# A change to a kernel

A Trainium2 kernel in raw Bass. Each change is traced through the code before it is run; then its result is given, and at the end why.

## The inputs

From the reference program:

~~~python
D_MODEL = 1024
BATCH = 1
SEQ = 512
DEPTH = 1
DEC_BATCH = 8
DEC_SEQ = 1
PAST_LEN = 2048
PAGE_SIZE = 128
N_META = 16
GLA_HEADS = 4
GLA_DK = 64
GLA_DV = 128
GLA_LOWRANK = 16
GLA_GATE_TAU = 16.0
GLA_CHUNK = 64
SWA_HEADS = 8
SWA_KV_HEADS = 2
SWA_HEAD_DIM = 64
SWA_GROUP = SWA_HEADS // SWA_KV_HEADS
WINDOW = 128
SWA_BLOCK = 128
NUM_BUCKETS = 32
MAX_DISTANCE = 128
N_EXPERTS = 32
TOP_K = 4
D_FF = 1024
SWIGLU_ALPHA = 1.702
SWIGLU_LIMIT = 7.0
MOE_BLOCK = 128
RMS_EPS = 1e-6
GLA_QK = GLA_HEADS * GLA_DK
GLA_V = GLA_HEADS * GLA_DV
SWA_Q = SWA_HEADS * SWA_HEAD_DIM
SWA_KV = SWA_KV_HEADS * SWA_HEAD_DIM
MIX_WIDTH = GLA_V + SWA_Q
IN_SIZES = (GLA_QK, GLA_QK, GLA_V, GLA_V, GLA_LOWRANK, SWA_Q, SWA_KV, SWA_KV)
D_IN = GLA_QK * 2 + GLA_V * 2 + GLA_LOWRANK + SWA_Q + SWA_KV * 2
kernel_name = "hymba_gla_swa_sink_moe_step"
_drawn_inputs = setup_inputs
def setup_inputs(seed: int = 0) -> dict:
    key = jax.random.key(seed)
    ks = iter(jax.random.split(key, 32))
    f32 = jnp.float32
    def nrm(shape, scale=1.0):
        return jax.random.normal(next(ks), shape, f32) * scale
    def gain(shape):
        return 1.0 + nrm(shape, 0.1)
    return {
        "x_prompt": nrm((BATCH, SEQ, D_MODEL)),
        "x_sample": nrm((DEC_BATCH, DEC_SEQ, D_MODEL)),
        "state_gla": nrm((DEPTH, DEC_BATCH, GLA_HEADS, GLA_DK, GLA_DV)),
        "cache_swa_k": nrm((DEPTH, DEC_BATCH, WINDOW, SWA_KV_HEADS, SWA_HEAD_DIM)),
        "cache_swa_v": nrm((DEPTH, DEC_BATCH, WINDOW, SWA_KV_HEADS, SWA_HEAD_DIM)),
        "meta_tokens": nrm((N_META, D_MODEL)),
        "rel_bias_table": nrm((NUM_BUCKETS, SWA_HEADS), 0.5),
        "g_mix": gain((DEPTH, D_MODEL)),
        "w_in": nrm((DEPTH, D_MODEL, D_IN), D_MODEL ** -0.5),
        "w_a_up": nrm((DEPTH, GLA_LOWRANK, GLA_QK), GLA_LOWRANK ** -0.5),
        "b_a": nrm((DEPTH, GLA_QK), 0.1),
        "g_gla_out": gain((DEPTH, GLA_DV)),
        "g_swa_out": gain((DEPTH, SWA_Q)),
        "attn_sinks": nrm((DEPTH, SWA_HEADS), 0.5),
        "w_out": nrm((DEPTH, MIX_WIDTH, D_MODEL), MIX_WIDTH ** -0.5),
        "g_ffn": gain((DEPTH, D_MODEL)),
        "w_router": nrm((DEPTH, D_MODEL, N_EXPERTS), D_MODEL ** -0.5),
        "b_router": nrm((DEPTH, N_EXPERTS), 0.01),
        "w_up": nrm((DEPTH, N_EXPERTS, D_MODEL, 2 * D_FF), D_MODEL ** -0.5),
        "b_up": nrm((DEPTH, N_EXPERTS, 2 * D_FF), 0.01),
        "w_down": nrm((DEPTH, N_EXPERTS, D_FF, D_MODEL), D_FF ** -0.5),
        "b_down": nrm((DEPTH, N_EXPERTS, D_MODEL), 0.01),
        "g_final": gain((D_MODEL,)),
    }
def setup_inputs(seed=0):
    import zlib
    import numpy as np
    out = dict(_drawn_inputs(seed))
    spreads = {}
    factors = {'attn_sinks': 8.0, 'b_up': 8.0, 'b_down': 8.0}
    for name, (base, spread) in spreads.items():
        noise = np.random.default_rng([zlib.crc32(name.encode()), seed]).standard_normal(out[name].shape)
        drawn = base * np.exp(spread * noise) if base else spread * noise
        out[name] = jnp.asarray(drawn.astype(out[name].dtype))
    for name, factor in factors.items():
        out[name] = (out[name] * factor).astype(out[name].dtype)
    return out
~~~

## The kernel

This version passes the check below. Parts that the changes do not touch are left out, as marked.

~~~python
import math
from contextlib import ExitStack
import concourse.bass as bass
from concourse import mybir
F32 = mybir.dt.float32
F32R = mybir.dt.float32r
BF16 = mybir.dt.bfloat16
I32 = mybir.dt.int32
U32 = mybir.dt.uint32
ALU = mybir.AluOpType
ACT = mybir.ActivationFunctionType
AX = mybir.AxisListType.X
P = 128
D = 1024
KT = D // P
SEQ, META, NS = 512, 16, 8
SMALL = META + NS
PT = SEQ // P
NTILE = PT + 1
T = SMALL + SEQ
HALF = T // 2
TOK = SEQ + NS
# ... lines 23 to 37 left out
EARLY_TILES = PT
# ... lines 39 to 44 left out
UPU, DNU = 8, 4
UPB = UPU + DNU
# ... lines 47 to 50 left out
def moe_layer(nc, x_prompt, x_sample, state_gla, cache_k, cache_v, meta, bias_tab, g_mix, w_in, w_a_up, b_a,
              g_gla, g_swa, sinks, w_out, g_ffn, w_router, b_router, w_up, b_up, w_down, b_down, g_final,
              bucket_hot, y_p, y_s, st_p, ck_p, cv_p, st_s, ck_s, cv_s):
    xn_dram = nc.dram_tensor("expert_inputs", (TOK, D), F32, kind="Internal").ap()
    slot_dram = nc.dram_tensor("slot_outputs", (TOK * TOPK, D), F32, kind="Internal").ap()
    xn_halves = xn_dram.rearrange("t (h x) -> (t h) x", h=2)
    slot_halves = slot_dram.rearrange("s (h x) -> (s h) x", h=2)
    skew_dram = nc.dram_tensor("bias_rows", (P, QH * 3 * P), F32, kind="Internal").ap()
    rows = [SMALL] + [P] * PT
    cols = [(0, SMALL)] + [(SMALL + P * i, SMALL + P * (i + 1)) for i in range(PT)]
    with ExitStack() as ctx:
# ... lines 62 to 103 left out
        xT = R("xT", [P, UPU, SUB])
# ... lines 105 to 112 left out
        xT_first = R("xT_first", [P, UPU, SUB])
# ... lines 114 to 131 left out
        S = Region(spare_at, R.at)
# ... lines 133 to 139 left out
        T_UNITS = [None] + [(SLOT[DNU + 2 * i], SLOT[DNU + 2 * i + 1]) for i in range(PT)]
# ... lines 141 to 164 left out
        B = Region(gla0 + 3 * 2 * T * 4, R.at)
# ... lines 166 to 174 left out
        B = Region(R.at, R.at + NS * 2 * DV * 4)
# ... lines 176 to 192 left out
        before = R("before", [P, P], BF16)
# ... lines 194 to 206 left out
        B = Region(SPL0, SPL0 + KT * T * 4)
        a_gla = B("a_gla", [P, GH, P])
        B.at += UPU * SUB * 4
# ... lines 210 to 212 left out
        B = Region(gla0, gla0 + 3 * 2 * T * 4)
# ... lines 214 to 217 left out
        B = Region(RAW0, w_ab_end)
        w_out_sb = B("w_out_sb", [P, KT, D])
        xr = B("xr", [P, D])
        B = Region(w_c0, x_at)
# ... lines 222 to 231 left out
        B = Region(x_at + D * 4, SPL0)
# ... lines 233 to 245 left out
        B = Region(tables_at, SPL0 + KT * T * 4)
# ... lines 247 to 261 left out
        zeros = B("zeros", [P, 2 * P])
# ... lines 263 to 265 left out
        ps = ctx.enter_context(nc.psum_tensor("ps", [P, 8, 512], F32))
# ... lines 267 to 274 left out
        consts, flanks, scan_set = sem("consts"), sem("flanks"), sem("scan_set")
# ... lines 276 to 298 left out
        slots_cleared, CLEARED = ld_tables, 4 * 16
# ... lines 300 to 304 left out
        hit_ready, list_psum, idx_ready, gathered = sem("hit_ready"), sem("list_psum"), sem("idx_ready"), sem("gathered")
        dests_made, lists_psum, lists_ready = sem("dests_made"), sem("lists_psum"), sem("lists_ready")
        y_free, x_held = sem("y_free"), sem("x_held")
        xT_ready, x0_psum = sem("xT_ready"), sem("x0_psum")
# ... lines 309 to 318 left out
        def bc(ap, axis, shape):
            return ap.unsqueeze(axis).to_broadcast(list(shape))
# ... lines 321 to 327 left out
        NROWP = 2 + 3 * PT
# ... lines 329 to 344 left out
        NCONST = 16 + 2 * NTILE
# ... lines 346 to 370 left out
        def _(pool):
            own = Own(pool, pool_own)
            made = Own(pool, consts)
# ... lines 374 to 399 left out
            assert made.n == NCONST - 2 * NTILE - 7
            for t in range(NTILE):
                first = SEQ - META if t == 0 else P * (t - 1)
# ... lines 403 to 407 left out
            made.do(pool.iota(slot_value[:, 0], pattern=[[2, TOPK]], base=2 * TOPK * (SEQ - META) + 1, channel_multiplier=2 * TOPK,
                              allow_small_or_imprecise_dtypes=True))
            made.do(pool.iota(slot_value[:, 1:NTILE], pattern=[[2 * TOPK * P, PT], [2, TOPK]], base=1, channel_multiplier=2 * TOPK,
# ... lines 411 to 420 left out
            made.do(pool.memset(zeros[:], 0.0))
# ... lines 422 to 428 left out
            pool.wait_ge(slots_cleared, CLEARED)
            last_row = pool.to_reg(2 * TOK - 1)
            last_out = pool.to_reg(2 * TOK * TOPK - 1)
            def gather(b, o=None):
# ... lines 433 to 441 left out
                pool.indirect_dma_start(x_rows[:], None, xn_halves,
                                        bass.IndirectOffsetOnAxis(ap=row_idx[:, 0:1], axis=0),
                                        bounds_check=last_row, oob_is_err=False).then_inc(gathered, 16)
# ... lines 445 to 459 left out
            pool.wait_ge(slots_cleared, CLEARED)
# ... lines 461 to 477 left out
        def _(sp):
            def load_up(e, j, cond):
                src = w_up[0, column(e)].rearrange("a (p c) n -> c p (a n)", c=UPU)[j]
# ... lines 481 to 485 left out
            def load_down(e, j, cond):
                src = w_down[0, column(e)].rearrange("a (p c r) n -> c p (a r n)", c=DNU, r=2)[j]
                if cond is None:
                    sp.dma_start(raw[:, SLOT[UPU + j], :], src).then_inc(landed[UPU + j], 16)
                else:
                    sp.sem_inc(weights_asked, 1)
                    sp.dma_start(raw[:, SLOT[UPU + j], :], src, cond=cond).then_inc(landed[UPU + j], 16)
            for j in range(UPU):
# ... lines 494 to 496 left out
            for i in range(PT):
# ... lines 498 to 502 left out
                half = slice(HF * (q // 2), HF * (q // 2) + HF)
                sp.dma_start(b_stage[quad, 0:2, :], b_up[0].rearrange("e (a n) -> e a n", a=2)[:, :, half]).then_inc(ld_biases, 16)
                sp.dma_start(b_stage[quad, 2, :], b_down[0][:, half]).then_inc(ld_biases, 16)
            sp.dma_start(states[:], state_gla[0].rearrange("b (r h) k v -> (h k) b r v", h=2)).then_inc(ld_sample, 16)
            sp.wait_ge(hT_psum, 2 * NTILE)
            for src, dst in ((cache_k, k_s), (cache_v, v_s)):
                for j0, j1 in ((0, WIN - 16), (WIN - 16, WIN - 1)):
                    sp.dma_start(dst[j0:j1, :, :], src[0, :, j0 + 1:j1 + 1].rearrange("b j g d -> j b (g d)")).then_inc(ld_sample, 16)
            sp.wait_ge(colp_psum, NCOLP)
            sp.dma_start(xr[0:META, :], meta).then_inc(ld_xr, 16)
            sp.dma_start(xr[META:SMALL, :], x_sample.rearrange("b s d -> (b s) d")).then_inc(ld_xr, 16)
            sp.wait_ge(sv_copied, 1)
            sp.dma_start(v_s[WIN - 1:WIN, :, :], sv[META:SMALL, 0, :]).then_inc(ld_new_rows, 16)
            sp.wait_ge(rowsT_copied, 1)
            sp.dma_start(k_s[WIN - 1:WIN, :, :], sk_rows_s[META:SMALL, :]).then_inc(ld_new_rows, 16)
            sp.dma_start(ck_p[0, 0].rearrange("j g d -> j (g d)"), ck_rows[:]).then_inc(outputs, 16)
            sp.wait_ge(outer_psum, NS // 2)
            sp.dma_start(w_out_sb[:], w_out[0].rearrange("(k p) n -> p k n", p=P)).then_inc(ld_wout, 16)
            sp.wait_ge(ld_sample, LOADED_SAMPLE)
            sp.wait_ge(ld_new_rows, 32)
            sp.dma_start(ck_s[0].rearrange("b j g d -> j b (g d)"), k_s[:]).then_inc(caches_stored, 16)
            sp.dma_start(cv_s[0].rearrange("b j g d -> j b (g d)"), v_s[:]).then_inc(caches_stored, 16)
            sp.wait_ge(s_state_made, NS)
            sp.dma_start(st_s[0].rearrange("b (r h) k v -> (h k) b r v", h=2), states[:]).then_inc(outputs, 16)
            sp.wait_ge(s_o_copied, 1)
            for g in range(KVH):
                for hh in range(4):
                    h = 4 * g + hh
                    sp.dma_start(mix_small[META:SMALL, D // 2 + HD * h:D // 2 + HD * h + HD],
                                 o_s[h:h + 1, :, HD * g:HD * g + HD]).then_inc(o_moved, 16)
            sp.wait_ge(s_pv_psum, 1)
            sp.wait_ge(caches_stored, 32)
            sp.wait_ge(skew_written, 16)
            skewed = bass.AP(tensor=skew_dram.tensor, offset=P - 1, ap=[[QH * 3 * P - 1, P], [3 * P, QH], [1, 2 * P]])
            sp.dma_start(bias_sb[:], skewed).then_inc(skew_read, 16)
# ... lines 538 to 543 stand in the diff
            sp.dma_start(st_p[0, 0].rearrange("(r h) k v -> (h k) r v", h=2), gla_state[:, 8]).then_inc(outputs, 16)
            for t in range(NTILE):
                n, lo = (NS, META) if t == 0 else (P, 0)
                first = SEQ if t == 0 else P * (t - 1)
                if t == PT:
                    sp.wait_ge(mixT_psum, 2)
                    sp.wait_ge(outputs, 4 * 16)
                    load_up(0, 0, None)
                    load_up(0, 1, None)
                    sp.wait_ge(max_ready, PT)
                    load_up(0, 2, None)
                    sp.wait_ge(pv_psum, PT)
                    load_up(0, 3, None)
                    sp.wait_ge(mixT_psum, 2 * NTILE)
                    load_up(0, 4, None)
                    sp.wait_ge(out_psum, NTILE)
                    for j in range(5, UPU):
                        load_up(0, j, None)
                sp.wait_ge(h2_ready, t + 1)
                if t == PT:
                    sp.wait_ge(slots_cleared, CLEARED)
                sp.dma_start(xn_dram[first:first + n, :], h2[lo:lo + n, :]).then_inc(h2_stored, 16)
                if t < PT:
                    sp.dma_start(xr[:], x_prompt[0, P * t:P * t + P, :]).then_inc(ld_xr, 16)
            sp.wait_ge(h2_stored, 16 * NTILE)
# ... lines 569 to 576 stand in the diff
            sp.dma_start(g_final_bc[:], g_final.rearrange("(a n) -> a n", a=1).to_broadcast([P, D])).then_inc(ld_gfinal, 16)
            with sp.Fori(2, nb) as b:
                e_up, new_up = expert(sp, b), is_new(sp, b)
                e_dn, new_dn = expert(sp, b - 1), is_new(sp, b - 1)
                for j in range(UPU):
                    sp.wait_ge(up_used, UPU * b + (j + 1 - UPU))
                    load_up(e_up, j, new_up)
                for j in range(DNU):
                    sp.wait_ge(dn_used, DNU * b + (j + 1))
                    load_down(e_dn, j, new_dn)
            def load_small():
                for i in range(2):
                    sp.dma_start(t_small[SUB * i:SUB * i + NS * TOPK, :],
                                 slot_dram[TOPK * SEQ:TOPK * (SEQ + NS), HF * i:HF * i + HF]).then_inc(t_loaded[0], 16)
            def load_last_down(e, j):
                src = w_down[0, column(e)].rearrange("a (p c r) n -> c p (a r n)", c=DNU, r=2)[j]
                sp.wait_ge(up_used, UPU * sent + (UPU + j + 1))
                sp.dma_start(raw[:, LAST_DOWN[j], :], src).then_inc(last_down_landed[j], 16)
            def unit_is_free(j):
                if j < UPU:
                    sp.wait_ge(up_used, UPU * sent + (UPU + j + 1))
                else:
                    sp.wait_ge(dn_used, DNU * nb + (j - UPU + 1))
            def load_slots(t):
                token = P * (t - 1)
                slots = slot_dram[TOPK * token:TOPK * (token + P), :].rearrange("(p k) n -> p k n", k=TOPK)
                unit_is_free(DNU + 2 * (t - 1))
                sp.dma_start(slot_pair(t, 0), slots[:, 0:2, :]).then_inc(t_loaded[t], 16)
                unit_is_free(DNU + 2 * (t - 1) + 1)
                sp.dma_start(slot_pair(t, 1), slots[:, 2:4, :]).then_inc(t_rest_loaded[t], 16)
            sent = sent_blocks(sp)
            e_dn = expert(sp, nb - 1)
            for j in range(DNU):
                load_last_down(e_dn, j)
            sp.wait_ge(scattered, 16 * sent)
# ... lines 612 to 614 left out
            parts = [(NS, META, SEQ)] + [(P, 0, P * i) for i in range(PT)]
# ... lines 616 to 621 left out
        def _(act):
# ... lines 623 to 713 left out
            take_gate(1)
            take_sv(1)
            for hf in range(2):
                act.wait_ge(ksT_psum, hf + 1)
                act.activation(kT_s[:, 4 * hf:4 * hf + 4, :], ps[:, hf, :].rearrange("p (b j) -> p b j", b=4),
                               ACT.Copy).then_inc(ksT_copied, 1)
            act.wait_ge(s_shifted, 1)
            act.activation(p_s[:], p_s[:], ACT.Exp).then_inc(s_exp, 1)
            act.activation(small_s[:, 2, :], small_s[:, 1, :], ACT.Exp).then_inc(s_exp, 1)
            for t in range(2, NTILE):
                take_gv(t)
                take_gate(t)
                take_sv(t)
                if t == 3:
                    roots(0)
            def softmax(t):
                act.wait_ge(max_ready, t)
                w0 = P - META if t == 1 else 0
                for h in range(QH):
                    act.activation(probs[:, h, w0:2 * P], probs[:, h, w0:2 * P], ACT.Exp, bias=soft[:, 1, h:h + 1],
                                   accum_out=soft[:, 2, h:h + 1]).then_inc(exp_done, 1)
                act.activation(soft[:, 3, :], soft[:, 3, :], ACT.Exp).then_inc(exp_done, 1)
            def move_pT(t):
                for q in range(4):
                    g, part = q // 2, q % 2
                    n = META if t == 1 and part == 0 else P
                    act.wait_ge(pT_psum, 4 * (t - 1) + q + 1)
                    act.activation(pT[0:n, q, :, :], ps[0:n, 4 + part, :].rearrange("p (h q) -> p h q", h=4),
                                   ACT.Copy).then_inc(pT_copied, 1)
            def take_small():
                act.wait_ge(out_psum, 1)
                for i in range(4):
                    act.activation(h2[0:SMALL, 256 * i:256 * i + 256], ps[QUAD[i], 6, 0:256], ACT.Copy).then_inc(small_out, 1)
            def clear_slots():
# ... lines 748 to 755 stand in the diff
                act.activation(norm[0:r, 25:26], norm[0:r, 24:25], ACT.Sqrt).then_inc(x2_root, 1)
            def finish(t):
                r = rows[t]
                for hf in range(2):
                    act.wait_ge(h2T_psum, 2 * t + hf + 1)
                    act.activation(mixT[:, 4 * hf:4 * hf + 4, 0:r],
                                   ps[:, 4 + hf, :].rearrange("p (k q) -> p k q", k=4)[:, :, 0:r], ACT.Copy).then_inc(h2T_ready, 1)
                act.wait_ge(part_psum, t + 1)
                act.wait_ge(ld_small, LOADED_SMALL)
                act.activation(lg_parts[:, 0:r], ps[:, 7, 0:r], ACT.Identity, bias=b_col[:]).then_inc(part_copied, 1)
                act.wait_ge(top_ready, t + 1)
                act.activation(norm[0:r, 32:36], top_v[0:r, 0:TOPK], ACT.Exp, bias=norm[0:r, 40:41],
                               accum_out=norm[0:r, 41:42]).then_inc(gate_exp, 1)
            def seed_up(b, banks):
                act.wait_ge(up_staged, b + 1)
                act.activation(ps[:, banks[0], :], bias_up[:, 0, :], ACT.Copy)
                act.activation(ps[:, banks[1], :], bias_up[:, 1, :], ACT.Copy).then_inc(up_seeded, 1)
            def take_turned(b, dst):
                for a in range(2):
                    act.wait_ge(x0_psum, 2 * b + a + 1)
                    for h in range(2):
                        act.activation(dst[SUB * h:SUB * h + SUB, 4 * a:4 * a + 4], turned(b, a, h), ACT.Copy).then_inc(xT_ready, 4)
            for t in range(NTILE):
                if t < PT:
                    softmax(t + 1)
                if t == 0:
                    take_small()
                    clear_slots()
                    move_pT(1)
                if t == PT:
                    act.wait_ge(banks_written, 2)
                    seed_up(0, FIRST_BANKS)
                    take_turned(0, xT_first)
                x2_rms(t)
                if 0 < t < PT:
                    move_pT(t + 1)
                if t < PT:
# ... lines 793 to 799 left out
            def hold(b):
                act.wait_ge(gathered, 16 * b + 16)
                act.wait_ge(xT_ready, 16 * b)
# ... lines 803 to 818 left out
            act.wait_ge(up_used, 2 * UPU)
# ... lines 820 to 853 left out
        def _(dve):
# ... lines 855 to 868 left out
            def take_hT(t):
                a, z = cols[t]
                for hf in range(2):
                    dve.wait_ge(hT_psum, 2 * t + hf + 1)
                    dve.tensor_tensor(hT[:, 4 * hf:4 * hf + 4, a:z],
                                      ps[:, 4 + (2 * t + hf) % 4, :].rearrange("p (k q) -> p k q", k=4)[:, :, 0:z - a],
                                      bc(g_mixT[:, 4 * hf:4 * hf + 4], 2, [P, 4, z - a]), ALU.mult).then_inc(hT_ready, 1)
# ... lines 876 to 902 left out
            for r in range(2):
# ... lines 904 to 906 left out
                step(dve.tensor_tensor(ks[:, r, SMALL:T].rearrange("p (c s) -> p c s", s=CHUNK),
                                       d[:, :, CHUNK - 1:CHUNK].to_broadcast([P, SEQ // CHUNK, CHUNK]), d, ALU.subtract))
# ... lines 909 to 922 left out
            dve.wait_ge(consts, NCONST)
# ... lines 924 to 971 left out
            do(dve.tensor_tensor(p_s[:], ps[0:QH, 2:4, :].rearrange("p a (b j) -> p (a b) j", b=4),
                                 bc(bias_s[:], 1, [QH, NS, WIN]), ALU.add))
# ... lines 974 to 976 left out
            step(dve.tensor_tensor(p_s[:], p_s[:], bc(small_s[:, 0, :], 2, [QH, NS, WIN]), ALU.subtract))
# ... lines 978 to 983 left out
            dve.tensor_tensor(p_s[:], p_s[:], bc(small_s[:, 3, :], 2, [QH, NS, WIN]), ALU.mult).then_inc(s_probs, 1)
            take_states(1)
            def mask_gla(t):
                dve.wait_ge(a_psum, t)
                for i in range(2):
                    dve.tensor_tensor(a_gla[:, i:GH:2, :], ps[:, 2 + i, 0:256].rearrange("p (h q) -> p h q", h=2),
                                      bc(same_chunk[:], 1, [P, 2, P]), ALU.mult).then_inc(a_masked, 1)
# ... lines 991 to 1018 left out
            def take_attention(t):
# ... lines 1020 to 1023 left out
                for g in range(KVH):
                    step(dve.tensor_tensor(
                        mix[:, D // 2 + 256 * g:D // 2 + 256 * g + 256].rearrange("p (h x) -> p h x", h=4),
                        ps[:, g, :].rearrange("p (h x) -> p h x", h=4)[:, :, HD * g:HD * g + HD],
                        bc(soft[:, 0, 4 * g:4 * g + 4], 2, [P, 4, HD]), ALU.mult))
# ... lines 1029 to 1059 left out
            def take_mixT(t, halves):
                r = rows[t]
                for hf in halves:
# ... lines 1063 to 1065 left out
                    dve.tensor_tensor(mixT[:, 4 * hf:4 * hf + 4, 0:r],
                                      ps[:, 4 + hf, :].rearrange("p (k q) -> p k q", k=4)[:, :, 0:r],
                                      bc(g_outT[:, 4 * hf:4 * hf + 4], 2, [P, 4, r]), ALU.mult).then_inc(mixT_ready, 1)
# ... lines 1069 to 1098 left out
            def route(t):
# ... lines 1100 to 1102 left out
                if t == 0:
                    dve.wait_ge(consts, NCONST + 2)
                do(dve.tensor_tensor(of, bc(slots_row[0:r, 0:NE], 1, [r, TOPK, NE]), bc(top_f[0:r, 0:TOPK], 2, [r, TOPK, NE]),
# ... lines 1106 to 1108 left out
                with nc.allow_low_precision(reason="zeros and ones"):
# ... lines 1110 to 1119 left out
            def stage_up():
                return dve.transpose(bias_up[:].rearrange("p a (c r) -> p (a c) r", r=32), bc(up_cols[:], 2, [P, 2 * COLS, 32]))
            def stage_down():
                return dve.transpose(bias_dn[:].rearrange("p (c r) -> p c r", r=32), bc(down_cols[:], 2, [P, COLS, 32]))
# ... lines 1124 to 1128 left out
            def indices(b):
                dve.wait_ge(list_psum, b + 1)
                if b:
                    dve.wait_ge(gathered, 16 * b)
                do(dve.tensor_reduce(found[:], ps[:, 5, 0:4], AX, ALU.add))
                dve.tensor_scalar(row_idx[:], found[:], far_half[:], None, ALU.add).then_inc(idx_ready, 1)
            def early_list():
# ... lines 1136 to 1142 left out
                indices(0)
# ... lines 1144 to 1169 left out
            for t in range(NTILE):
                residual(t)
                if t < PT:
# ... lines 1173 to 1177 left out
                if t < PT:
                    take_mixT(t + 1, (0,))
                choose(t)
                if t < PT:
# ... lines 1182 to 1187 left out
                if t == PT - 1:
# ... lines 1189 to 1194 left out
            def destinations():
                start = ps[:, ORDER_BANK, 0:NE]
                do(dve.scalar_tensor_tensor(own_pos[:], bc(start, 1, [P, NTILE, NE]), float(SUB), pos_table[:], ALU.mult, ALU.add))
                do(dve.tensor_tensor(own_pos_k[:], chosen[:], bc(own_pos[:], 2, [P, NTILE, TOPK, NE]), ALU.mult))
                do(dve.tensor_reduce(dest[:], own_pos_k[:], AX, ALU.add))
                do(dve.tensor_scalar(dest_block[:], dest[:], 1.0 / SUB, -0.5 - 0.5 / SUB, ALU.mult, ALU.add))
                do(dve.tensor_scalar(dest_block[:], dest_block[:], ROUND, -ROUND, ALU.add, ALU.add))
                do(dve.scalar_tensor_tensor(dest_slot[:], dest_block[:], -float(SUB), dest[:], ALU.mult, ALU.add))
            def placements(k):
                step(dve.tensor_tensor(at_slot[:, k], bc(slots_row[:, 1:SUB + 1], 1, [P, NTILE, SUB]),
                                       bc(dest_slot[:, :, k], 2, [P, NTILE, SUB]), ALU.is_equal))
                do(dve.tensor_tensor(at_block[:, k], bc(slots_row[:, 0:BLKS], 1, [P, NTILE, BLKS]),
                                     bc(dest_block[:, :, k], 2, [P, NTILE, BLKS]), ALU.is_equal))
                do(dve.tensor_tensor(at_block[:, k], at_block[:, k], bc(slot_value[:, :, k], 2, [P, NTILE, BLKS]), ALU.mult))
                dve.sem_inc(dests_made, 1)
            def lists():
                dve.wait_ge(lists_psum, 1)
                told = ps[:, 5, P:P + BLKS]
                real, token, row = lst[:, 0], lst[:, 1], lst[:, 2]
                step(dve.tensor_scalar(real, told, 0.0, -(FAR + 1.0), ALU.is_gt, ALU.mult))
                do(dve.tensor_scalar(token, told, 0.5 / TOPK, -0.5, ALU.mult, ALU.add))
                step(dve.scalar_tensor_tensor(out_idx_all[:], told, far_half[:], real, ALU.add, ALU.add))
                do(dve.tensor_scalar(token, token, ROUND, -ROUND, ALU.add, ALU.add))
                do(dve.tensor_scalar(row, token, 2.0, far_half[:], ALU.mult, ALU.add))
                do(dve.scalar_tensor_tensor(row_idx_all[:], row, 1.0, real, ALU.add, ALU.add))
                dve.sem_inc(lists_ready, 1)
            dve.wait_ge(pos_psum, 2)
            do(dve.scalar_tensor_tensor(pos_table[:], ps[:, POS_BANK, 0:NTILE * NE].rearrange("p (t e) -> p t e", t=NTILE), 1.0,
                                        m_keep[:], ALU.add, ALU.mult))
            do(dve.scalar_tensor_tensor(pos_table[:, PT, 0:1], m_keep[:, PT, 0:1], early_pad[:], pos_table[:, PT, 0:1],
                                        ALU.mult, ALU.add))
            do(dve.tensor_scalar(shifted[:].unsqueeze(2), pos_table[:, :, 0:1], float(SUB), None, ALU.subtract))
            compare(shifted[:].unsqueeze(2))
            count = ps[:, POS_BANK, NTILE * NE:(NTILE + 1) * NE]
            step(dve.tensor_copy(counts[:, 1:NE], count[:, 1:NE]))
# ... lines 1230 to 1239 stand in the diff
            all_many = rank_many[:, NE - 1:NE]
            step(dve.tensor_scalar(blk_count[:], blk_count[:], 1.0, None, ALU.add))
            step(dve.tensor_scalar(weight[:, 0:1], all_many, -1.0, NE + 1.0, ALU.mult, ALU.add))
            step(dve.tensor_scalar(weight[:, 1:2], all_many, 1.0, None, ALU.add))
            do(dve.tensor_scalar(key_many[:], rank_many[:], 2.0, -1.0, ALU.mult, ALU.add))
            do(dve.scalar_tensor_tensor(key[:], slots_row[:, 0:NE], 2.0, key_many[:], ALU.mult, ALU.subtract))
            step(dve.tensor_scalar(key_many[:], key_many[:], weight[:, 0:1], 0.5, ALU.mult, ALU.add))
            do(dve.tensor_scalar(key[:], key[:], weight[:, 1:2], None, ALU.mult))
            do(dve.tensor_tensor(key_many[:], key_many[:], key[:], ALU.subtract))
            do(dve.tensor_tensor(key_many[:], key_many[:], many, ALU.mult))
            do(dve.tensor_tensor(key[:], key[:], key_many[:], ALU.add))
            do(dve.memset(key[:, 0:1], -1.0))
            step(dve.tensor_tensor(own_pair[:, 0, :], key[0:NE, :], ident[0:NE, 0:NE], ALU.mult))
            step(dve.tensor_tensor(own_pair[:, 1, :], blk_count[0:NE, :], ident[0:NE, 0:NE], ALU.mult))
            settle()
            do(dve.tensor_reduce(own_cols[:], own_pair[:], AX, ALU.add))
            do(dve.tensor_scalar(blocks_ahead[:], key[0:NE, :], own_cols[:, 0:1], own_cols[:, 1:2], ALU.is_gt, ALU.mult))
            dve.sem_inc(order_made, 1)
            step(dve.tensor_reduce(blk_cols[:, 3:4], blk_count[:], AX, ALU.add))
            dve.wait_ge(order_psum, 1)
            start = ps[:, ORDER_BANK, 0:NE]
            step(dve.tensor_tensor(blk_end[:], blk_count[:], start, ALU.add))
            step(dve.tensor_scalar(one_hot[:, 1, :], start, pidx[:], None, ALU.is_equal))
            step(dve.tensor_scalar(one_hot[:, 3, :], start, pidx[:], None, ALU.is_le))
            settle()
            do(dve.scalar_tensor_tensor(one_hot[:, 3, :], blk_end[:], pidx[:], one_hot[:, 3, :], ALU.is_gt, ALU.mult))
            step(dve.tensor_tensor(one_hot[:, 0, :], one_hot[:, 3, :], slots_row[:, 0:NE], ALU.mult))
            step(dve.tensor_tensor(one_hot[:, 2, :], start, one_hot[:, 3, :], ALU.mult))
            settle()
            do(dve.tensor_reduce(blk_cols[:, 0:3], one_hot[:, 0:3, :], AX, ALU.add))
            do(dve.tensor_scalar(blk_cols[:, 2:3], blk_cols[:, 2:3], pidx[:], -float(SUB), ALU.subtract, ALU.mult))
            for i in range(3):
                step(dve.tensor_scalar(blk_diag[:, i, :], ident[0:BLKS, 0:BLKS], blk_cols[0:BLKS, i:i + 1], None, ALU.mult))
            settle()
# ... lines 1274 to 1285 left out
            dve.wait_ge(slots_cleared, CLEARED)
            def clamp(b, banks=(0, 1)):
                dve.wait_ge(up_used, UPU * b + UPU)
# ... lines 1289 to 1302 left out
            def turn_x(b, part):
                early = 6
                first, last = ((0, early), (early, UPU))[part]
                dve.wait_ge(x_held, b)
                dve.wait_ge(up_used, UPU * b + (last - UPU))
                turn(lambda p, group: xT[p, first:last, 32 * group:32 * group + 32],
                     lambda p, parity: x_hold[p].rearrange("p (q r c) -> p q c r", q=2, c=UPU)[:, parity, first:last], xT_ready)
# ... lines 1310 to 1333 left out
            indices(2)
# ... lines 1335 to 1368 left out
            dve.sem_inc(xT_ready, 16)
# ... lines 1370 to 1419 left out
        def _(pe):
# ... lines 1421 to 1426 left out
            pe.wait_ge(consts, 1)
# ... lines 1428 to 1492 left out
            def state_products(p):
                if p:
                    pe.wait_ge(state_made, 2 * p - 1)
                    pe.wait_ge(gv_copied, p + 1)
                    pe.wait_ge(sv_copied, min(p + 1, PT))
# ... lines 1498 to 1513 left out
            for i in range(PT):
# ... lines 1515 to 1637 left out
                    unread(1)
                turn(1)
                if t == 1:
                    unread(1)
                weigh(0)
                weigh(1).then_inc(pv_psum, 1)
            def mix_out(t):
                r = rows[t]
                src = mix if t else mix_small
                pe.wait_ge(mix_ready, t + 1)
                if t == 0:
                    pe.wait_ge(gv_copied, NTILE)
                    pe.wait_ge(gate_made, NTILE)
                    pe.wait_ge(state_made, 9)
                for hf in range(2):
                    for k in range(4):
                        ins = pe.transpose(ps[:, 4 + hf, P * k:P * k + r], src[0:r, P * (4 * hf + k):P * (4 * hf + k + 1)],
                                           ident[0:r, 0:r])
                    ins.then_inc(mixT_psum, 1)
                if t == 0:
                    pe.wait_ge(ld_wout, 16)
                    pe.wait_ge(sv_copied, NTILE)
                    for k in range(KT):
                        pe.wait_ge(mixT_ready, k // 4 + 1)
                        for i in range(4):
                            ins = mm(ps[32 * i:32 * i + SMALL, 6, 0:256], mixT[:, k, 0:r], w_out_sb[:, k, 256 * i:256 * i + 256],
                                     start=(k == 0), stop=(k == KT - 1))
                    ins.then_inc(out_psum, 1)
                    gla_weights(1)
                    return
                sum_parts(t - 1)
                for k in range(KT):
                    if k == 5 and t < PT:
                        gla_weights(t + 1)
# ... lines 1672 to 1681 stand in the diff
                        ins = mm(ps[0:r, 6 + n, :], mixT[:, k, 0:r], w_out_sb[:, k, 512 * n:512 * n + 512], start=(k == 0),
                                 stop=(k == KT - 1))
                ins.then_inc(out_psum, 1)
            def turn_h2(t):
                r = rows[t]
                pe.wait_ge(h2_ready, t + 1)
                for hf in range(2):
                    for k in range(4):
                        ins = pe.transpose(ps[:, 4 + hf, P * k:P * k + r], h2[0:r, P * (4 * hf + k):P * (4 * hf + k + 1)],
                                           ident[0:r, 0:r])
                    ins.then_inc(h2T_psum, 1)
            def router(t):
                r = rows[t]
                for k in range(KT):
                    pe.wait_ge(h2T_ready, 2 * t + k // 4 + 1)
                    i = k % 4
                    ins = mm(ps[32 * i:32 * i + 32, 7, 0:r], w_router_sb[:, k, :], mixT[:, k, 0:r], start=(k < 4), stop=(k >= 4))
                ins.then_inc(part_psum, 1)
            def sum_parts(t):
                r = rows[t]
                pe.wait_ge(part_copied, t + 1)
                mm(ps[0:r, 7, 256:256 + NE], lg_parts[:, 0:r], sum_ident[:], start=True, stop=True).then_inc(lg_psum, 1)
            def early_positions():
                pe.wait_ge(routed, EARLY_TILES)
                for t in range(EARLY_TILES + 1):
                    dst = ps[:, 0, t:t + 1]
                    for i in range(t):
                        ins = mm(dst, ones_b[:], m_keep[:, i, 0:1], start=(i == 0), stop=(i == EARLY_TILES - 1))
                    if t < EARLY_TILES:
                        ins = mm(dst, before[:], m_keep[:, t, 0:1], start=(t == 0), stop=True)
                ins.then_inc(pos_psum, 1)
            def find(b, tiles=NTILE):
                pe.wait_ge(hit_ready, b + 1)
                for t in range(tiles):
                    ins = mm(ps[:, 5, 0:4], hit[:, t].rearrange("p u s -> p (u s)"), slot_cols[:, t, :], start=(t == 0),
                             stop=(t == tiles - 1))
                ins.then_inc(list_psum, 1)
            def mark_written(banks):
                for bank in banks:
                    ins = mm(ps[:, bank, :], ones_b[:], ones_b[:].unsqueeze(1).to_broadcast([P, HF // P, P]), start=True, stop=True)
                ins.then_inc(banks_written, 1)
            def turn_rows(b):
                pe.wait_ge(gathered, 16 * b + 16)
                for a in range(2):
                    for c in range(4):
                        ins = pe.transpose(ps[0:SUB, TURN_BANKS[b][a], P * c:P * c + P], x_rows[:, 4 * a + c:HF:UPU], ident[:])
                    ins.then_inc(x0_psum, 1)
            def up_products(j, rows_in, banks):
                for bank in range(2):
                    for i in range(2):
                        c = FF * bank + HF * i
                        ins = mm(ps[SUB * i:SUB * i + SUB, banks[bank], :], rows_in[:, j, :],
                                 raw[:, SLOT[j], c:c + HF], start=False, stop=(j == UPU - 1), skip_group_check=True)
                ins.then_inc(up_used, 1)
            def first_up(j):
                if j == 0:
                    pe.wait_ge(up_seeded, 1)
                if j in (0, 4):
                    pe.wait_ge(xT_ready, 8 + 2 * j)
                pe.wait_ge(landed[j], 32)
                up_products(j, xT_first, FIRST_BANKS)
            score(1)
            for t in range(NTILE):
                mix_out(t)
                if t < PT:
# ... lines 1747 to 1763 stand in the diff
                    for t in range(NTILE):
                        for i in range(2):
                            ins = mm(ps[SUB * i:SUB * i + SUB, 5, P:P + BLKS], at_slot[:, k, t, :], at_block[:, k, t, :],
                                     start=(k == 0 and t == 0), stop=(k == TOPK - 1 and t == NTILE - 1))
                ins.then_inc(lists_psum, 1)
            pe.wait_ge(routed, NTILE)
            for t in range(NTILE + 1):
                dst = ps[:, POS_BANK, NE * t:NE * t + NE]
                for i in range(t):
                    ins = mm(dst, ones_b[:], m_keep[:, i, :], start=(i == 0), stop=(i == NTILE - 1))
# ... lines 1774 to 1782 stand in the diff
            mm(ps[:, ORDER_BANK, 0:NE], ones_f[0:NE, :], blocks_ahead[:], start=True, stop=True).then_inc(order_psum, 1)
            turn_rows(1)
            pe.drain().then_inc(mixer_left, 1)
            def table():
                pe.wait_ge(over_made, 1)
                mm(ps[:, ORDER_BANK, TABLE_AT:TABLE_AT + 3 * BLKS], ones_f[:], blk_diag[:].rearrange("p a b -> p (a b)"), start=True,
                   stop=True).then_inc(over_psum, 1)
            def up(b):
                pe.wait_ge(up_seeded, b + 1)
                pe.wait_ge(xT_ready, 16 * b + 16)
                for j in range(UPU):
                    pe.wait_ge(landed[j], 16 * b + 16)
                    up_products(j, xT, (0, 1))
# ... lines 1796 to 1806 stand in the diff
                    if j in (0, 4):
                        pe.wait_ge(xT_ready, 40 + 2 * j)
                    pe.wait_ge(landed[j], 48)
                    up_products(j, xT, (0, 1))
                    if j == 4:
                        place()
            def down(b, aT, units, at_last=False):
                pe.wait_ge(down_seeded, b + 1)
                pe.wait_ge(aT_ready, 8 * b + 8)
                for j in range(DNU):
                    if at_last:
                        pe.wait_ge(last_down_landed[j], LAST_DOWN_LANDED)
                    else:
                        pe.wait_ge(landed[UPU + j], 16 * b + 16)
                    for r in range(2):
                        for i in range(2):
                            ins = mm(ps[SUB * i:SUB * i + SUB, 2, :], aT[:, j, r, :],
                                     raw[:, units[j], D * r + HF * i:D * r + HF * i + HF], start=False,
                                     stop=(j == DNU - 1 and r == 1), skip_group_check=True)
                    ins.then_inc(dn_used, 1)
                    if at_last and j == 1:
                        rows_ahead(0)
                        rows_ahead(2)
                    if at_last and j == 2:
                        turn_small()
                        turn_hits(5)
            def turn_hits(told):
                pe.wait_ge(hits_made, told)
                for t in range(NTILE):
                    r = rows[t]
                    ins = pe.transpose(ps[:, 3 + t // 4, P * (t % 4):P * (t % 4) + r], t_hit[0:r, t].rearrange("p a s -> p (a s)"),
                                       ident[0:r, 0:r])
                ins.then_inc(hitT_psum, 1)
            def turn_small():
                pe.wait_ge(small_made, 1)
                pe.transpose(ps[:, 4, P:P + SMALL], small_hit[0:SMALL, :], ident[0:SMALL, 0:SMALL])
# ... lines 1843 to 1849 stand in the diff
            pe.wait_ge(table_made, 1)
            nb = block_count(pe)
            with pe.Fori(3, nb) as b:
                up(b)
                down(b - 1, aT, SLOT[UPU:])
            def rows_ahead(t):
                r = rows[t]
                for n in range(2):
                    half = slice(SUB * n, SUB * n + SUB)
                    mm(ps[0:r, pair_bank(t) + n, :], t_hitT_ahead[half, t, 0:r], y_rows[half, :], start=True, stop=False)
            turn_hits(4)
            pe.wait_ge(hitT_copied, 3)
            down(nb - 1, aT_last, LAST_DOWN, True)
            def rest_slots(t):
                r = rows[t]
                pe.wait_ge(t_rest_loaded[t], T_REST)
                for n in range(2):
                    for k in range(2):
                        ins = mm(ps[0:r, pair_bank(t) + n, :], t_diag[0:r, t, k, 0:r], slot_pair(t, 1)[0:r, k, 512 * n:512 * n + 512],
                                 start=False, stop=(k == 1))
                ins.then_inc(t_pairs, 1)
            def last_rows(t):
                r = rows[t]
                for n in range(2):
                    half = slice(SUB * n, SUB * n + SUB)
                    ins = mm(ps[0:r, pair_bank(t) + n, :], t_hitT[half, t, 0:r], y_last[half, :], start=False,
                             stop=(0 < t < FIRST_SHARED))
                if 0 < t < FIRST_SHARED:
                    ins.then_inc(t_pairs, 1)
            def small_slots():
                pe.wait_ge(t_loaded[0], 32)
                for n in range(2):
                    half = slice(SUB * n, SUB * n + NS * TOPK)
                    ins = mm(ps[0:SMALL, pair_bank(0) + n, :], small_hitT[half, :], t_small[half, :], start=False, stop=True)
                ins.then_inc(t_pairs, 1)
# ... lines 1885 to 1888 left out
            for t in range(PT):
# ... lines 1890 to 1902 left out
_OUTS = [(1, SEQ, D), (NS, 1, D), (1, 1, GH, DK, DV), (1, 1, WIN, KVH, HD), (1, 1, WIN, KVH, HD), (1, NS, GH, DK, DV),
# ... lines 1904 to 1909 left out
def kernel(**inputs):
# ... lines 1911 to 1920 left out
    hot = _np.zeros((BUCKETS, WIN), _np.float32)
# ... lines 1922 to 1930 left out
~~~

## The check

Each version is built for the chip and then run in the instruction-level simulator with its race detector on. The run must end, and the outputs must be finite and agree with the reference within bounds. A version can fail by a data race, a semaphore race, a deadlock, NaN or inf, wrong values, a read of memory that it has not written, or a refusal by the build. The simulator fills memory that was never written with NaN and refuses most reads of bytes that still belong to an earlier tile.

## Change 1, to the kernel above

~~~diff
--- before.py
+++ after.py
@@ -538,6 +538,9 @@
             sp.wait_ge(rowp_psum, NROWP)
             sp.dma_start(g_ffn_bc[:], g_ffn[0:1, :].to_broadcast([P, D])).then_inc(ld_attn, 16)
             sp.dma_start(w_router_sb[:], w_router[0].rearrange("(k p) n -> p k n", p=P)).then_inc(ld_attn, 16)
+            sp.wait_ge(consts, NCONST + 1)
+            sp.dma_start(xn_dram[SEQ - P:SEQ, :].rearrange("p (h x) -> p h x", h=4),
+                         bc(zeros[:], 1, [P, 4, 2 * P])).then_inc(slots_cleared, 16)
             sp.wait_ge(sv_copied, NTILE)
             sp.dma_start(cv_p[0, 0].rearrange("j g d -> j (g d)"), sv[:, NTILE - 1, :]).then_inc(outputs, 16)
             sp.wait_ge(state_made, 9)
@@ -569,8 +572,6 @@
             sp.wait_ge(caches_stored, 2 * 16)
             sp.wait_ge(lg_psum, NTILE)
             for j in range(DNU):
-                if j == 2:
-                    sp.wait_ge(gathered, 2 * 16)
                 load_down(0, j, None)
             sp.wait_ge(table_made, 1)
             nb = block_count(sp)
@@ -748,8 +749,6 @@
                 act.wait_ge(consts, NCONST + 1)
                 act.dma_start(slot_dram.rearrange("s (h x) -> (s h) x", h=4).rearrange("(p k) x -> p k x", p=P),
                               bc(zeros[:], 1, [P, 4 * TOK * TOPK // P, 2 * P])).then_inc(slots_cleared, 16)
-                act.dma_start(xn_dram[SEQ - P:SEQ, :].rearrange("p (h x) -> p h x", h=4),
-                              bc(zeros[:], 1, [P, 4, 2 * P])).then_inc(slots_cleared, 16)
             def x2_rms(t):
                 r = rows[t]
                 act.wait_ge(x2_var, t + 1)
@@ -1230,10 +1229,10 @@
             step(dve.tensor_scalar(counts[:, 0:1], count[:, 0:1], early_pad[:], float(SUB + 1), ALU.add, ALU.max))
             step(dve.memset(one_hot[:, 0, :], 1.0))
             settle()
+            indices(1)
             for m in range(EXTRA):
                 step(dve.tensor_scalar(over[:, m, :], counts[:], float(SUB * (m + 1)), None, ALU.is_gt))
             settle()
-            indices(1)
             many = over[:, 0, :]
             step(dve.tensor_reduce(blk_count[:], over[:].rearrange("p m e -> p e m"), AX, ALU.add))
             do(dve.tensor_tensor_scan(rank_many[:], one_hot[:, 0, :], many, 0.0, ALU.mult, ALU.add))
@@ -1672,10 +1671,12 @@
                     pe.wait_ge(mixT_ready, 2 * t + k // 4 + 1)
                     if t == PT and k == 2:
                         early_positions()
-                    if t == PT and k == 5:
+                    if t == PT and k == 3:
                         find(0, EARLY_TILES)
-                    if t == PT and k == 6:
+                    if t == PT and k == 4:
                         mark_written(FIRST_BANKS)
+                    if t == PT and k == 7:
+                        turn_rows(0)
                     for n in range(2):
                         if k == 0 and n == 1:
                             pe.wait_ge(top_ready, t)
@@ -1747,17 +1748,16 @@
                     gla(t + 1)
                     attend(t + 1)
                 else:
-                    turn_rows(0)
-                    first_up(0)
+                    for j in range(3):
+                        first_up(j)
                 turn_h2(t)
                 if t + 2 < NTILE:
                     score(t + 2)
                 if t == PT:
-                    first_up(1)
+                    first_up(3)
                 router(t)
-            first_up(2)
             sum_parts(PT)
-            first_up(3)
+            first_up(4)
             def place():
                 for k in range(TOPK):
                     pe.wait_ge(dests_made, k + 1)
@@ -1774,9 +1774,9 @@
                 if t < NTILE:
                     ins = mm(dst, before[:], m_keep[:, t, :], start=(t == 0), stop=True)
             ins.then_inc(pos_psum, 1)
-            first_up(4)
+            first_up(5)
             find(1)
-            for j in range(5, UPU):
+            for j in range(6, UPU):
                 first_up(j)
             mark_written((0, 1))
             pe.wait_ge(order_made, 1)
@@ -1796,11 +1796,13 @@
             def second_up():
                 pe.wait_ge(up_seeded, 2)
                 for j in range(UPU):
-                    if j in (0, 4):
-                        pe.wait_ge(xT_ready, 24 + 2 * j)
+                    if j in (0, 2):
+                        pe.wait_ge(xT_ready, 24 + 4 * j)
+                    if j == 2:
+                        find(2)
                     up_products(j, xT, (0, 1))
-                    if j == 4:
-                        find(2)
+                    if j == 6:
+                        turn_rows(2)
             def third_up():
                 pe.wait_ge(up_seeded, 3)
                 for j in range(UPU):
@@ -1843,7 +1845,6 @@
             pe.sem_inc(dn_used, 2 * DNU)
             table()
             second_up()
-            turn_rows(2)
             down(0, aT, SLOT[UPU:])
             third_up()
             down(1, aT, SLOT[UPU:])
~~~

### Trace

1. The hunks in order.
- SP gains `wait_ge(consts, NCONST + 1)` and the zero store to `xn_dram[SEQ - P:SEQ]`, incrementing `slots_cleared`.
- SP loses `wait_ge(gathered, 2 * 16)` ahead of `load_down(0, 2)`, which writes `SLOT[UPU + 2]`.
- ACT loses the same zero store.
- DVE runs `indices(1)` before the `over` comparisons: bank 5, `found`, `row_idx`.
- PE `mix_out(PT)`: `find(0)` goes from k=5 to k=3, `mark_written(FIRST_BANKS)` from 6 to 4, and `turn_rows(0)` enters at k=7.
- PE tail: `first_up` 0 to 2 stand before `turn_h2(PT)`, 3 before `router`, 4 after `sum_parts(PT)`, 5 before `find(1)`, 6 and 7 after.
- PE `second_up`: the `xT_ready` waits move to j=0 and j=2, `find(2)` to j=2 before its products, `turn_rows(2)` to after j=6.
- The later `turn_rows(2)` call is removed.

2. Zero store: does every waiter still see the right count? `slots_cleared` is `ld_tables` and `CLEARED` is 64. The two clear stores still add 32, now from two queues. The waits of Pool, SP and DVE are for 64, which needs all contributions in full. The Trainium skill warns that partial DMA increments mix on a shared semaphore; a wait for the full total cannot be met by a partial set. An earlier wait for 32 is not printed. SP issues the new store only after `skew_written` 16 and `rowp_psum` NROWP, downstream of the bias rows. A table wait feeding those rows is thus behind it; any other is unseen.

3. Data of that store: `made.do(pool.memset(zeros[:], 0.0))` counts on `consts`, and NCONST + 1 is the threshold ACT also uses before reading `zeros`. The rows are 384 to 511. Earlier h2 stores write 512 to 519, 0 to 127, 128 to 255 and 256 to 383, which are disjoint. The store for t=4 writes 384 to 511, after `sp.wait_ge(slots_cleared, CLEARED)`. The write-after-write is closed. The DMA broadcasts a source, which the skill allows, and its destination names each element once.

4. Can the new SP wait close a cycle? SP now holds back the `cv_p` store, the `st_p` store and the next `xr` loads until Pool clears `zeros`. Pool's waits before that memset are left out. The `xr` rows for tile 0 are requested earlier, and the state work up to `state_made` 9 needs nothing from SP after this point in the printed lines. No printed cycle exists.

5. Removed `gathered` 32 wait. Does `load_down(0, 2)` overwrite something that block 1's gather needs? SP has already waited `lg_psum` NTILE, so the router has read `mixT` and `w_router_sb`. `slot_cols`, an input of `find(1)`, must survive until `find(2)`, which runs after these loads in either version. `row_idx` is likewise reused by `indices(2)`. The address of `SLOT[UPU + 2]` is not printed, so a buffer dead exactly at that gather cannot be excluded, but none is named.

6. `find(0)` at k=3. It writes `ps[:, 5, 0:4]`. At k=5 the preceding wait was `mixT_ready` 2·4+5//4+1 = 10; at k=3 it is only 9. Value 9 says DVE has read bank 4; bank 5 may still be under `take_mixT(4)` half 1. Is that a bank collision? `find` starts with `pe.wait_ge(hit_ready, 1)`. The early hits need `pos_psum` 1, issued at k=2, and `early_list` is a DVE function defined for that purpose. `take_mixT(4, (0,))` precedes `choose(3)`; the other half and the call to `early_list` fall in omitted lines, where the `t < PT` block stands before the `t == PT - 1` block. If the second half is in the first block, as this layout indicates, DVE's strict FIFO puts the bank 5 read before the hits. The printed code points to order; the deciding call is omitted.

7. `mark_written(FIRST_BANKS)` at k=4. The wait there is 2·4+1+1 = 10, the same as at k=6, and `find(0)` with its `hit_ready` wait is before it in both orders. Every wait preceding the old position precedes the new one. Closed. The group in banks 6 and 7 stays open across it, but `FIRST_BANKS` hold the block 0 seeds while DVE later reads 6 and 7 for the residual; these must be separate for the seed to survive.

8. `turn_rows(0)` at k=7 waits `gathered` 16 before the last products, so `out_psum` 5 now depends on gather 0. Chain: `find(0)` at k=3 gives `list_psum` 1, `indices(0)` gives `idx_ready`, and Pool gathers. The stores of tiles 0 to 3 are issued by SP before its t=4 waits. Would the gather need tile 4? That would be a cycle, since `h2_ready` 5 needs `out_psum` 5. The rows 384 to 511 are zeroed before the gather (`pool.wait_ge(slots_cleared, CLEARED)`), and the list covers `EARLY_TILES` = 4 tiles, which makes tile 4's store unnecessary. Pool's exact h2 wait is left out.

9. Banks of `turn_rows(0)`. Were a turn bank 6 or 7, the old place, straight after `out_psum`, would have collided with the residual's read, so the open groups are not touched. For banks 4 and 5, `mixT_ready` 10 is already met, and `gathered` 16 follows the bank 5 list read. For bank 0, the early position column is consumed before hits exist. Each possible reader is behind `gathered` or `mixT_ready`.

10. `first_up` 0 to 2: `up_seeded` 1 and `xT_ready` 8 come from ACT at t=PT, before `x2_rms(4)`, needing `x0_psum` from k=7. `landed[0..2]` 32 come from SP loads gated by `mixT_psum`, `outputs` and `max_ready`, all met before. j=3 is gated by `pv_psum` 4. j=4 needs `xT_ready` 16, given by the same `take_turned(0)`. j=5 needs a load issued after `out_psum` 5. No cycle. `load_down` needs `lg_psum` 5, and `first_up(3)` before it does not need `load_down`.

11. `indices(1)` earlier: it waits `list_psum` 2 from `find(1)`, which needs `first_up(5)` and `hit_ready` 2. `compare(shifted...)` precedes it on DVE. Its PE side has no wait on `over` or `order_made` before `find(1)`. `counts` is settled before the call, and the later `over` steps touch neither `found` nor `row_idx`. Closed.

12. `second_up`: thresholds are 24+0 = 24 at j=0 and 24+8 = 32 at j=2; slices 0 to 3 arrive at 24 and 4 to 7 at 32, so j=4 is covered by program order. `find(2)` follows the 32 wait, so any turned bank of block 1 has been read, as at its old place after j=4. `hit_ready` 3 protects `hit`. Does DVE make these hits only after some `up_used` beyond 10? Those lines are omitted; `clamp(0)` needs just 8.

13. `turn_rows(2)` after j=6 waits `gathered` 48 with `up_used` at 15. A cycle forms if `indices(2)` stands after `clamp(1)`, which waits 16. `indices(2)` is printed right after the helper definitions; the lines between are omitted. `list_psum` 3 is already provided at j=2. ACT's `wait_ge(up_used, 2 * UPU)` before later work protects `xT` for j=7, as `turn_rows(2)` writes only PSUM. This call had no printed wait for a read of block 1's products before, so its turn banks are likely not banks 0 and 1.

14. Weighing: no fault is certain. The riskiest access is `find(0)` writing bank 5 after only `mixT_ready` 9; its `hit_ready` wait, fed from DVE after `take_mixT`, closes it. Next come the waits for `gathered` 16 at k=7 and 48 after j=6, neither shown to cycle, and the unseen address behind the dropped SP wait. The forecast is a pass.

Verdict before the run: it passes the check (chance of passing: 71 in 100).

### Result

The version passed the check. It also gave the right result on a Trainium2 chip.

## Why change 1 passed

A near version failed with a data race:

~~~text
PsumBankConflict: PSUM bank conflict (core 0): PE WRITE(ps) and the earlier Activation READ(ps) both use PSUM bank 5, partitions 0-31, and nothing orders them: the earlier instruction is Activation instruction #187 and engine PE is only synchronized with Activation instructions through #185.
Prior Instruction I-1208 : ACT Activation out=[dt.float32@xT_70_set+33024:[[512, 64], [1, 256]]] in=[dt.float32@ps_set+2624:[[4096, 64], [128, 4], [1, 64]], 0, 1, 0] func=ActivationFunctionType.Copy  update:S[xT_ready]+=4
[cut]
~~~

From that version to this one:

~~~diff
--- before.py
+++ after.py
@@ -1797,9 +1797,9 @@
                 pe.wait_ge(up_seeded, 2)
                 for j in range(UPU):
-                    if j in (0, 4):
-                        pe.wait_ge(xT_ready, 24 + 2 * j)
+                    if j in (0, 2):
+                        pe.wait_ge(xT_ready, 24 + 4 * j)
+                    if j == 2:
+                        find(2)
                     up_products(j, xT, (0, 1))
-                    if j == 1:
-                        find(2)
                     if j == 6:
                         turn_rows(2)
~~~

The place most easily broken is `find(2)` in `second_up`, moved from after slice 4 to before slice 2. `find` writes `ps[:, 5, 0:4]`. The message shows ACT copying turned rows out of the same bank: offset 2624 is 5·512 + 64.

`take_turned` makes two copies per half, each with `xT_ready` += 4. For block 1 the first half brings the count from 16 to 24 and the second to 32. The near version waited for 24 at j=0, called `find(2)` after j=1, and reached the wait for 32 only at j=4. PE was therefore "only synchronized with Activation instructions through #185", which does not cover #187's read of bank 5. Its 4-column write and the columns from 64 onward that #187 reads are disjoint, but the conflict is by bank and partitions, as the message and the Trainium skill's PSUM page both say.

The passing version computes 24 + 4·2 = 32 at j=2 and calls `find(2)` after that wait, so both halves have been read. In the kernel before the change, `xT_ready` 32 at j=4 stood ahead of `find(2)`. `hit_ready` orders the hits from DVE, and `find` itself has no wait on ACT.

The trace in hindsight. The forecast was right. Step 12 decided it: "`find(2)` follows the 32 wait, so any turned bank of block 1 has been read". Its thresholds 24 and 32 recount correctly, as do 9 and 10 in steps 6 and 7, and 15 and 48 in step 13.
Step 5's claim that `find(2)` "runs after these loads in either version" has no printed line ordering it. Step 14 ranked `find(0)` riskiest; the near run puts the exposed access at `find(2)`.
Steps 4, 5, 6, 8, 12 and 13 left points to omitted lines. Step 13 also guessed that the turn banks are not 0 and 1, and that ACT's `up_used` wait protects `xT`.
The pass settles the feared cycles through `gathered` 16 and 48, and shows no race from the dropped SP wait.

To carry over. When a matmul that writes a shared PSUM bank is moved earlier among staged waits, check that the wait ahead of its new place covers the last read of that bank by the other engine, even where the columns differ.
